# A change to a kernel

A Trainium2 kernel in raw Bass. Each change is traced through the code before it is run; then its result is given, and at the end why.

## The inputs

From the reference program:

~~~python
D_MODEL = 1024
BATCH = 1
SEQ = 256
DEPTH = 1
DEC_BATCH = 8
DEC_SEQ = 4
PAST_LEN = 2048
PAGE_SIZE = 128
D_RNN = D_MODEL
N_GATE_BLOCKS = 8
GATE_BLOCK = D_RNN // N_GATE_BLOCKS
CONV_A_WIDTH = 4
RG_C = 8.0
D_CONF = D_MODEL
CONF_WIDTH = 31
N_EXPERTS = 32
TOP_K = 4
D_EXPERT = D_MODEL
SWIGLU_LIMIT = 7.0
SWIGLU_ALPHA = 1.702
EPS = 1e-6
D_IN = D_RNN + 2 * D_CONF + 2 * D_MODEL
kernel_name = 'hawk_conformer_moe_parallel_step'
_drawn_inputs = setup_inputs
def setup_inputs(seed: int = 0) -> dict:
    key = jax.random.key(seed)
    ks = jax.random.split(key, 40)
    f32 = jnp.float32
    nrm = lambda k, shape, s: jax.random.normal(k, shape, f32) * s
    L = DEPTH
    lam_u = jax.random.uniform(ks[10], (L, D_RNN), f32, minval=0.9, maxval=0.999)
    lam_s = lam_u ** (1.0 / RG_C)
    return {
        'x_prompt': nrm(ks[0], (BATCH, SEQ, D_MODEL), 1.0),
        'x_sample': nrm(ks[1], (DEC_BATCH, DEC_SEQ, D_MODEL), 1.0),
        'state_conv_a': nrm(ks[2], (L, DEC_BATCH, CONV_A_WIDTH - 1, D_RNN), 1.0),
        'state_h': nrm(ks[3], (L, DEC_BATCH, D_RNN), 0.5),
        'state_conf': nrm(ks[4], (L, DEC_BATCH, CONF_WIDTH - 1, D_CONF), 0.5),
        'g_mix': 1.0 + nrm(ks[5], (L, D_MODEL), 0.02),
        'w_in': nrm(ks[6], (L, D_MODEL, D_IN), D_MODEL ** -0.5),
        'w_conv_a': nrm(ks[7], (L, CONV_A_WIDTH, D_RNN), CONV_A_WIDTH ** -0.5),
        'b_conv_a': nrm(ks[8], (L, D_RNN), 0.02),
        'w_rg_a': nrm(ks[9], (L, N_GATE_BLOCKS, GATE_BLOCK, GATE_BLOCK), GATE_BLOCK ** -0.5),
        'b_rg_a': nrm(ks[11], (L, D_RNN), 0.02),
        'w_rg_x': nrm(ks[12], (L, N_GATE_BLOCKS, GATE_BLOCK, GATE_BLOCK), GATE_BLOCK ** -0.5),
        'b_rg_x': nrm(ks[13], (L, D_RNN), 0.02),
        'rg_lambda': jnp.log(lam_s) - jnp.log1p(-lam_s),
        'w_conf_dw': nrm(ks[14], (L, CONF_WIDTH, D_CONF), CONF_WIDTH ** -0.5),
        'b_conf_dw': nrm(ks[15], (L, D_CONF), 0.02),
        'g_conf_ln': 1.0 + nrm(ks[16], (L, D_CONF), 0.02),
        'b_conf_ln': nrm(ks[17], (L, D_CONF), 0.02),
        'w_conf_pw': nrm(ks[18], (L, D_CONF, D_MODEL), D_CONF ** -0.5),
        'b_conf_pw': nrm(ks[19], (L, D_MODEL), 0.02),
        'w_out': nrm(ks[20], (L, D_MODEL, D_MODEL), D_MODEL ** -0.5),
        'g_ffn': 1.0 + nrm(ks[21], (L, D_MODEL), 0.02),
        'w_router': nrm(ks[22], (L, D_MODEL, N_EXPERTS), D_MODEL ** -0.5),
        'b_router': nrm(ks[23], (L, N_EXPERTS), 0.01),
        'w_gate': nrm(ks[24], (L, N_EXPERTS, D_MODEL, D_EXPERT), D_MODEL ** -0.5),
        'b_gate': nrm(ks[25], (L, N_EXPERTS, D_EXPERT), 0.02),
        'w_up': nrm(ks[26], (L, N_EXPERTS, D_MODEL, D_EXPERT), D_MODEL ** -0.5),
        'b_up': nrm(ks[27], (L, N_EXPERTS, D_EXPERT), 0.02),
        'w_down': nrm(ks[28], (L, N_EXPERTS, D_EXPERT, D_MODEL), D_EXPERT ** -0.5),
        'b_down': nrm(ks[29], (L, N_EXPERTS, D_MODEL), 0.02),
        'g_final': 1.0 + nrm(ks[30], (D_MODEL,), 0.02),
    }
def setup_inputs(seed=0):
    import zlib
    import numpy as np
    out = dict(_drawn_inputs(seed))
    spreads = {}
    factors = {'b_rg_a': 12.833,
     'b_conf_ln': 3.131,
     'b_router': 3.109,
     'b_gate': 6.605,
     'b_up': 8.0,
     'b_down': 6.285,
     'g_final': 21.28,
     'b_rg_x': 5.056}
    for name, (base, spread) in spreads.items():
        noise = np.random.default_rng([zlib.crc32(name.encode()), seed]).standard_normal(out[name].shape)
        drawn = base * np.exp(spread * noise) if base else spread * noise
        out[name] = __import__('jax').numpy.asarray(drawn.astype(out[name].dtype))
    for name, factor in factors.items():
        out[name] = (out[name] * factor).astype(out[name].dtype)
    return out
~~~

## The kernel

This version passes the check below. Parts that the changes do not touch are left out, as marked.

~~~python
from contextlib import ExitStack
import numpy as np
import concourse.bass as bass
from concourse import mybir
from concourse.alu_op_type import AluOpType as ALU
ACT = mybir.ActivationFunctionType
F32 = mybir.dt.float32
BF16 = mybir.dt.bfloat16
I32 = mybir.dt.int32
AX_X = mybir.AxisListType.X
P = 128
D = 1024
NT = D // P
T_P = 256
SEQS, STEPS = 8, 4
T_S = SEQS * STEPS
T = T_P + T_S
TILES = 3
T_PAD = TILES * P
KA, KC = 4, 31
HA, HC = KA - 1, KC - 1
E = 32
CAP = 64
EPS = 1e-6
RG_C = 8.0
LIMIT, ALPHA = 7.0, 1.702
W_DW, W_CA, B_CA, B_RA, B_RX, LAM, B_DW, G_LN, B_LN, B_PW = 0, 31, 35, 36, 37, 38, 39, 40, 41, 42
N_PAR = 43
SLOTS = 6
KQ = NT // 2
SLOT = 4096
MIX_CHUNKS = 14
EARLY = 8
AHEAD = 5
TILE_ORDER = (2, 0, 1)
BK_GU, BK_D, BK_X, BK_SEL, BK_HT, BK_OUT = 0, 2, 3, 4, 5, 6
BANKS = 7
OUT_BANKS = (BK_OUT, BK_GU, BK_SEL)
# ... lines 39 to 63 left out
JOBS = mixer_jobs()
JOB = {name: j for j, (name, _) in enumerate(JOBS)}
def emptied_before(j, who):
    return sum(w == who for _, w in JOBS[:j + 1])
def build(nc, A, O):
    with ExitStack() as ctx:
        def sb(name, shape, dt=F32):
            return ctx.enter_context(nc.sbuf_tensor(name, shape, dt))
        def sem(name):
            return ctx.enter_context(nc.semaphore(name))
        ring = sb("ring", [P, SLOTS, SLOT])
        acc = sb("acc", [P, TILES, D])
# ... lines 76 to 80 left out
        g_ffn = sb("g_ffn_c", [P, NT])
        ident = sb("ident", [P, P])
# ... lines 83 to 89 stand in the diff
        ones_h = sb("ones_h", [P, P], BF16)
        h0 = sb("h0", [P, NT, SEQS])
        stat = sb("stat", [P, 8 * TILES])
# ... lines 93 to 103 left out
        at = [0]
# ... lines 105 to 148 left out
        at[0] = 0
        h_tok = take(SLOT)[:, 0:TILES * D].rearrange("p (i d) -> p i d", i=TILES)
        h_cm_w = take(NT * T_PAD)
# ... lines 152 to 157 stand in the diff
        x_e_w = take(2 * NT * CAP)
        x_e = x_e_w.rearrange("p (k b s) -> p k b s", b=2, k=NT)
        hid_t_w = take(2 * NT * CAP)
        hid_t = hid_t_w.rearrange("p (b k q s) -> p b k q s", b=2, k=KQ, q=2)
        st_h = hid_t_w[:, 0:D]
        h_rest = hid_t_w[:, 0:D]
        y_e = take(D)
# ... lines 165 to 172 left out
        sel_w = sel_w_w.rearrange("p (i d s) -> p i d s", i=TILES, d=2)
        inv_b = sel_w_w[:, 0:3 * P // 2].bitcast(BF16).rearrange("p (s t) -> p s t", s=3)
        inv_r = sel_w_w[:, 3 * P // 2:3 * P // 2 + P]
        sel_t = take(T_PAD)
        lgr = sel_t[:, 0:TILES * (E + 4)].rearrange("p (i e) -> p i e", i=TILES)
        pick = take(2 * 2 * CAP // 2).bitcast(BF16).rearrange("p (b m s) -> p b m s", b=2, m=2)
# ... lines 179 to 184 left out
        ps = ctx.enter_context(nc.psum_tensor("ps", [P, 8, 512], F32))
# ... lines 186 to 197 left out
        s_part = sem("bias_parts_steps")
        s_btab = sem("bias_tables_ready")
        s_zrow = sem("spare_rows_cleared")
        s_gfin = sem("g_final_row_loaded")
        s_gps = sem("g_final_half_spread")
        s_gsb = sem("g_final_half_in_sbuf")
# ... lines 204 to 210 left out
        used = sem("chunks_used")
        filled = sem("psum_filled")
# ... lines 213 to 219 left out
        s_sq = sem("squares_summed")
        s_ms = sem("mean_squares_ready")
        s_root = sem("roots_ready")
# ... lines 223 to 252 left out
        s_low = sem("h_low_parts_ready")
# ... lines 254 to 267 left out
        s_pickd = sem("down_bias_picks_ready")
        s_xg = sem("piece_inputs_gathered")
        s_xe = sem("piece_inputs_in_sbuf")
        s_gc = sem("gate_clamped")
# ... lines 272 to 278 stand in the diff
        s_htp = sem("hidden_turned")
        s_hts = sem("hidden_t_in_sbuf")
        s_stp = sem("selection_turned")
        s_sts = sem("selection_t_in_sbuf")
# ... lines 283 to 291 stand in the diff
        s_fin = sem("final_rows_ready")
        s_end = sem("results_stored")
        def flat(ap):
            n = len(ap.shape)
            return ap if n == 2 else ap.rearrange({3: "a b c -> (a b) c", 4: "a b c d -> (a b c) d"}[n])
# ... lines 297 to 301 left out
        w_down = A["w_down"][0].rearrange("e (q p k) n -> e q p (k n)", q=2, k=KQ)
        HALF = SLOT // 2
        def cols(t):
            return slice(t // KQ * 512 + t % KQ, (t // KQ + 1) * 512, KQ)
        def slot_half(n, h):
            return ring[:, n % SLOTS, h * HALF:(h + 1) * HALF]
# ... lines 308 to 315 left out
        def d_chunk(e, q):
            past = type(e) is not int or e > AHEAD or (e, q) == (AHEAD, 1)
# ... lines 318 to 323 stand in the diff
            return 32 * (n // SLOTS + 1) - (16 if n % SLOTS == 0 else 0)
        def slot_of(m):
            return (MIX_CHUNKS + m) % SLOTS
# ... lines 327 to 342 left out
        def more_pieces(eng, most, piece, before=None, after=None):
            with eng.If(most > CAP):
                done = eng.alloc_register("pieces_done")
                eng.reg_mov(done, 0)
                with eng.Fori(1, -(-T // CAP)) as r:
                    if before is not None:
                        before(r)
                    with eng.Fori(0, E) as e:
                        count = eng.value_load(counts[0:1, bass.ds(e, 1)], min_val=0, max_val=T)
                        with eng.If(count > r * CAP):
                            piece(e, eng.snap(done), r)
                            eng.reg_add(done, done, 1)
                if after is not None:
                    after()
        with nc.Block() as block:
            @block.sync
            def _(sp):
# ... lines 360 to 453 left out
                most = longest(sp)
# ... lines 455 to 459 left out
                with sp.Fori(EARLY + 2, E) as e:
                    for q in range(4):
# ... lines 462 to 484 stand in the diff
                pool.memset(tri[:], 1.0).then_inc(s_seed, 1)
                pool.memset(ones[:], 1.0 / D).then_inc(s_const, 1)
# ... lines 487 to 496 left out
                pool.tensor_tensor(cntf[:, 0:E], ident[:, 0:E], ident[:, E:2 * E], ALU.add).then_inc(s_seed, 1)
                pool.wait_ge(s_seed, 3)
                pool.tensor_tensor(bias_rows[:], cntf[:, 0:E], ident[:, 2 * E:3 * E], ALU.add).then_inc(s_const, 1)
                pool.wait_ge(s_va[1], 16)
                for name, r, n in (("w_conf_dw", W_DW, KC), ("w_conv_a", W_CA, KA), ("b_conv_a", B_CA, 1),
                                   ("b_rg_a", B_RA, 1), ("b_rg_x", B_RX, 1), ("rg_lambda", LAM, 1), ("b_conf_dw", B_DW, 1),
# ... lines 503 to 509 stand in the diff
                                       A[("b_gate", "b_up", "b_down")[m]][0]).then_inc(s_bias[m], 16)
                def split_bias(m):
                    pool.wait_ge(s_bias[m], 48)
                    for s in range(3):
                        n = (3 - s) * E
                        ins = pool.tensor_copy(bias[0:n, m, :], raw_bias[m][0:n, :])
                        if s == 2:
# ... lines 517 to 527 stand in the diff
                        v = vx[:, cc, HC:HC + T_P]
# ... lines 529 to 549 left out
                        split_bias(c // 2 - 1)
# ... lines 551 to 556 stand in the diff
                pool.tensor_copy(new_cols[:, :, R_VS:R_XP].rearrange("p c (s t) -> p c s t", s=SEQS),
# ... lines 558 to 562 left out
                for c in range(1, NT):
# ... lines 564 to 567 left out
                    pool.tensor_tensor(v_sum, vc[:, 0, :] if c == 1 else v_sum, vc[:, c, :], ALU.add).then_inc(s_vsum, 1)
                for c in range(1, NT):
# ... lines 570 to 572 left out
                    pool.tensor_tensor(v_sq[0], v_sq[0], v_sq[c], ALU.add).then_inc(s_vsq, 1)
# ... lines 574 to 583 stand in the diff
                act.dma_start(g_mix[:], A["g_mix"][0].rearrange("(p k) -> p k", k=NT)).then_inc(s_gain, 16)
                act.dma_start(acc[0:T_S, 2, :], flat(A["x_sample"])).then_inc(s_x[2], 16)
                act.wait_ge(s_const, 1)
                act.activation(stat[:, 8 * TILES - 1:], ones[:, 0:1], ACT.Sqrt)
                def empty(name):
                    act.wait_ge(filled, JOB[name] + 1)
                    return bank(JOB[name])
                def square(i, dst, sums):
                    act.activation(dst, acc[:, i, :], ACT.Square, accum_out=stat[:, sums + i:sums + i + 1]).then_inc(s_sq, 1)
                def root(i, n, means):
                    act.wait_ge(s_ms, n)
                    act.activation(stat[:, means + 3 + i:means + 4 + i], stat[:, means + i:means + i + 1],
                                   ACT.Sqrt).then_inc(s_root, 1)
# ... lines 597 to 770 left out
                def expert(e, b, pair):
                    if b == 0:
                        selection(pair - 1)
                    turned(e - 1, 1 - b)
                    sigmoid(e)
                    if type(e) is not int or e < E - 1:
                        output(e - 1, 1 - b, d_chunk(e - 1, 1))
# ... lines 778 to 837 stand in the diff
                def fill(name):
                    j = JOB[name]
# ... lines 840 to 1069 left out
                def gather_pair(e, half):
                    if half == 0:
                        pe.wait_ge(s_sel, e)
                        if type(e) is int and e == 2:
                            pe.wait_ge(s_split, 2 * TILES)
                            pe.wait_ge(s_low, TILES)
                            pe.wait_ge(s_zrow, 1)
                    pe.wait_ge(s_xe, e + half)
                    gather_half(BK_X, half)
                def gate_up_bias(k, b, m, bk=BK_GU):
                    if m == 0:
                        pe.wait_ge(s_pick, k + 1)
# ... lines 1082 to 1089 stand in the diff
                        for h in range(2):
                            if h == 0 and t == KQ // 2 and halves:
# ... lines 1092 to 1095 left out
                def gate_up_chunk(b, q, slot, fill, bk=BK_GU, last=None, halves=False):
                    pe.wait_ge(landed[slot], fill)
                    gate_up_rows(b, q, ring[:, slot, :], q % 2 == 1 if last is None else last, bk, halves).then_inc(used, 1)
                def gate_up(k, b, slots, fills, spread=None, early_waits=None, paired=True):
                    gate_up_bias(k, b, 0)
                    pe.wait_ge(s_xe, k + (2 - b if paired else 1))
                    for q in range(4):
# ... lines 1103 to 1109 stand in the diff
                def turn_selection(k, g):
# ... lines 1111 to 1116 left out
                def hidden_ready(k):
                    pe.wait_ge(s_hid, k + 1)
                    if not (type(k) is int and k == 0):
                        pe.wait_ge(s_hts, k)
# ... lines 1121 to 1124 left out
                def down_bias(k, b, bk=BK_D):
                    pe.wait_ge(s_hts, k + 1)
                    pe.wait_ge(s_pickd, k + 1)
                    if not (type(k) is int and k == 0):
                        if bk == BK_D:
                            pe.wait_ge(s_y, k)
# ... lines 1131 to 1138 stand in the diff
                            ins = nc.tensor.matmul(ps[h * CAP:(h + 1) * CAP, bk, :], hid_t[:, b, k % KQ, k // KQ, :],
                                                   w[:, h * 512:(h + 1) * 512], start=False, stop=(k == NT - 1))
                    return ins
                def down_chunk(b, q, slot, fill, bk=BK_D):
                    pe.wait_ge(landed[slot], fill)
                    rows = [ring[:, slot, t * D:(t + 1) * D] for t in range(4)]
                    down_rows(b, 4 * q, rows, bk).then_inc(used, 1)
                def down(k, b, slots, fills, gathered=None):
                    for q in range(2):
# ... lines 1148 to 1154 left out
                        elif type(k) is int and (k, q) == (0, 1):
                            pe.wait_ge(s_fdr, 32)
                            pe.wait_ge(landed[slots[q]], fills[q])
                            here = [ring[:, slots[q], t * D:(t + 1) * D] for t in range(2)]
# ... lines 1159 to 1165 stand in the diff
                    if bk is None:
# ... lines 1167 to 1176 stand in the diff
                                                   y_e[:, c * 256:(c + 1) * 256], start=True, stop=True)
                    ins.then_inc(s_sc, 1)
# ... lines 1179 to 1202 left out
                slots, fills = slots_from(0, 7), fills_from(0, 7)
# ... lines 1204 to 1216 left out
                for q in range(2, 4):
                    gate_up_chunk(1, q, slots[3 + q], fills[3 + q], BK_OUT)
                hidden_ready(0)
# ... lines 1220 to 1232 stand in the diff
                            down_bias(EARLY, 1 - b)
                            pe.wait_ge(s_early, 96)
                            down_rows(1 - b, 0, early_down[0:4])
                            gather_pair(e + 1, 1)
                            down_rows(1 - b, 4, early_down[4:]).then_inc(s_dearly, 1)
                        else:
                            down(e - 1, 1 - b, *ring_place(d_chunk, e - 1, 2, since), gathered=e + 1 if b else None)
# ... lines 1240 to 1258 stand in the diff
                hidden_ready(E - 1)
                turn_selection(E - 1, E // 2 - 1)
# ... lines 1261 to 1312 stand in the diff
                    gather(k, 0)
                    gate_up(k, 0, slots_from(N_CHUNKS, 4), fills_from(N_CHUNKS, 4, n), paired=False)
                    hidden_ready(k)
                    turn_selection(k, g)
# ... lines 1317 to 1324 stand in the diff
                def link(ins):
                    steps[0] += 1
                    ins.then_inc(ord_v, 1)
                    dve.wait_ge(ord_v, steps[0])
                def full(name):
                    dve.wait_ge(filled, JOB[name] + 1)
# ... lines 1331 to 1337 left out
                def mean_square(i, n, sums):
                    m = sums + 3 + i
                    dve.wait_ge(s_sq, n)
                    V.tensor_scalar(stat[:, m:m + 1], stat[:, m - 3:m - 2], 1.0 / D, EPS, ALU.mult, ALU.add).then_inc(s_ms, 1)
                def inverse(i, n, sums):
                    m = sums + 3 + i
                    dve.wait_ge(s_root, n if n <= TILES else n + 1)
                    link(V.reciprocal(stat[:, m + 6:m + 7], stat[:, m + 3:m + 4]))
                    return stat[:, m + 6:m + 7]
# ... lines 1347 to 1639 left out
                def hidden(k):
# ... lines 1641 to 1644 left out
                    V.scalar_tensor_tensor(hid, u_e, 1.0, g_e, ALU.add, ALU.mult).then_inc(s_prod, 1)
# ... lines 1646 to 1666 stand in the diff
# ... lines 1667 to 1698 left out
# ... lines 1699 to 1704 stand in the diff
                        add_tile(pair - 1, 0)
# ... lines 1706 to 1736 left out
                def last_add(i, c):
                    g = E // 2 - 1
                    if c == 0:
                        dve.wait_ge(s_sca, i + 1)
# ... lines 1741 to 1768 stand in the diff
                    take_inputs(k, 0)
                    clamp_gate(k, N_CHUNKS + 6 * n + 1)
# ... lines 1771 to 1791 stand in the diff
# ... lines 1792 to 1808 left out
~~~

## The check

Each version is built for the chip and then run in the instruction-level simulator with its race detector on. The run must end, and the outputs must be finite and agree with the reference within bounds. A version can fail by a data race, a semaphore race, a deadlock, NaN or inf, wrong values, a read of memory that it has not written, or a refusal by the build. The simulator fills memory that was never written with NaN and refuses most reads of bytes that still belong to an earlier tile.

## Change 1, to the kernel above

~~~diff
--- before.py
+++ after.py
@@ -83,7 +83,10 @@
         ones = sb("ones", [P, P])
         slot_no = sb("slot_no", [P, CAP])
         bias_rows = sb("bias_rows", [P, E], BF16)
-        bias = sb("bias", [P, 3, D], BF16)
+        bias_w = sb("bias", [P, 3 * D // 2])
+        bias = bias_w[:, :].bitcast(BF16).rearrange("p (m n) -> p m n", m=3)
+        BR = 3 * E
+        gain_row = bias_w[BR:BR + 1, 0:D]
         st_rows = sb("st_rows", [P, D])
         tri = sb("tri", [P, P], BF16)
         tri_s = sb("tri_s", [P, P], BF16)
@@ -152,6 +155,9 @@
         h_cm = h_cm_w.rearrange("p (i k t) -> p i k t", i=TILES, k=NT)
         spare = ws[:, 0:SLOT]
         g_fin = ws[:, SLOT:SLOT + D]
+        acc_s = acc[:, 2, 0:256]
+        g_fin_s = acc[:, 2, 256:512]
+        same_token = acc[:, 2, 512:512 + P]
         w_rg_w = w_rg[:].rearrange("p m c n -> p (m c n)")
         h_split = take(3 * 2 * D // 2).bitcast(BF16).rearrange("p (s i d) -> p s i d", s=3, i=2)
         h_rows = take(D // 2).bitcast(BF16)
@@ -272,7 +278,6 @@
         s_uc = sem("up_clamped")
         s_gu0 = sem("first_gate_up_complete")
         s_dearly = sem("early_down_complete")
-        s_last = sem("last_rows_landed")
         s_sig = sem("gate_sigmoid_ready")
         s_prod = sem("gate_up_product_ready")
         s_hid = sem("hidden_ready")
@@ -283,9 +288,16 @@
         s_y = sem("piece_output_in_sbuf")
         s_sc = sem("output_spread_to_tokens")
         s_add = sem("output_added")
-        s_left = sem("last_left_columns_loaded")
-        s_right = sem("last_right_columns_upper_rows_loaded")
-        s_yb = sem("last_right_columns_in_sbuf")
+        s_lastd = [sem(f"last_down_{n}_loaded") for n in ("upper_half", "fifth_and_sixth_row", "seventh_row", "eighth_row")]
+        s_yl = sem("last_output_left_columns_half_in_sbuf")
+        s_yr = sem("last_output_right_columns_in_sbuf")
+        s_pack = sem("sample_rows_packed")
+        s_same = sem("same_token_matrix_steps")
+        s_gains = sem("packed_gain_ready")
+        s_prem = sem("left_of_tile_1_times_gain")
+        s_dot = sem("sample_squares_summed")
+        s_fr = sem("final_factors_ready")
+        s_fina = sem("final_left_of_tile_1_ready")
         s_sca = sem("last_left_columns_spread")
         s_adda = sem("last_left_columns_added")
         s_sum = sem("output_complete")
@@ -318,6 +330,7 @@
             return 6 * e + 7 + q - later(e, EARLY) - past - (4 if type(e) is int and e == E - 1 else 0)
         N_CHUNKS = d_chunk(E - 1, 1) + 1
         SHORT = d_chunk(0, 1)
+        LAST_ROWS = [[(0, 4)], [(0, 2), (2, 3), (3, 4)]]
         BY_HALVES = range(SLOTS, 2 * SLOTS - 1)
         HALVED = [m for m in BY_HALVES if m != SHORT]
         def mix_landed(n):
@@ -462,23 +475,26 @@
                         load(e, gu_chunk(e, q), slot_of(gu_chunk(EARLY + 2, q)), "gu", q)
                     for q in range(2):
                         load(e - 1, d_chunk(e - 1, q), slot_of(d_chunk(EARLY + 1, q)), "d", q)
-                w_last = A["w_down"][0][E - 1].rearrange("(q p k) n -> q p k n", q=2, k=KQ)
-                for c in range(2):
-                    m = d_chunk(E - 1, c)
+                for q in range(2):
+                    m = d_chunk(E - 1, q)
                     sp.wait_ge(used, m - SLOTS + 1)
-                    for q in range(2):
-                        here = (s_right, s_last)[q] if c else s_left
-                        sp.dma_start(slot_half(MIX_CHUNKS + m, q).rearrange("p (k n) -> p k n", k=KQ),
-                                     w_last[q, :, :, c * 512:(c + 1) * 512]).then_inc(here, 16)
+                    for n, (lo, hi) in enumerate(LAST_ROWS[q]):
+                        sp.dma_start(ring[:, slot_of(m), lo * D:hi * D],
+                                     w_down[E - 1, q, :, lo * D:hi * D]).then_inc(s_lastd[q + n], 16)
                 def load_piece(e, n, r):
                     for q in range(6):
                         load(e, N_CHUNKS + 6 * n + q, slot_of(N_CHUNKS + q), "gu" if q < 4 else "d", q % 4)
-                more_pieces(sp, most, load_piece, after=lambda: sp.wait_ge(s_fin, 2 * TILES))
-                for i in range(TILES):
-                    sp.wait_ge(s_fin, i + 1)
-                    dst = O[0][0, i * P:(i + 1) * P, :] if i < 2 else flat(O[1])
-                    sp.dma_start(dst, h_tok[0:min(P, T - i * P), i, :]).then_inc(s_end, 16)
-                sp.wait_ge(s_end, 48)
+                more_pieces(sp, most, load_piece, after=lambda: sp.wait_ge(s_fin, 8))
+                for c in (1, 0):
+                    sp.wait_ge(s_fin, 2 - c)
+                    sp.dma_start(O[0][0, 0:P, c * 512:(c + 1) * 512], h_tok[:, 0, c * 512:(c + 1) * 512]).then_inc(s_end, 16)
+                sp.wait_ge(s_fin, 3)
+                sp.wait_ge(s_fina, 1)
+                sp.dma_start(O[0][0, P:2 * P, :], h_tok[:, 1, :]).then_inc(s_end, 16)
+                sp.wait_ge(s_fin, 4)
+                for c in range(4):
+                    sp.dma_start(flat(O[1])[:, c * 256:(c + 1) * 256], h_tok[c * T_S:(c + 1) * T_S, 2, 0:256]).then_inc(s_end, 16)
+                sp.wait_ge(s_end, 7 * 16)
             @block.gpsimd
             def _(pool):
                 pool.memset(ident[:], 0.0).then_inc(s_seed, 1)
@@ -503,7 +519,7 @@
                                    ("g_conf_ln", G_LN, 1), ("b_conf_ln", B_LN, 1), ("b_conf_pw", B_PW, 1)):
                     pool.dma_start(par_rows[r:r + n, :], A[name][0] if n > 1 else A[name]).then_inc(s_par, 16)
                 pool.wait_ge(s_scl, NT)
-                pool.memset(bias[:, :, :], 0.0)
+                pool.memset(bias_w[:, :], 0.0).then_inc(s_part, 1)
                 def load_bias(m):
                     for r in range(3):
                         pool.dma_start(raw_bias[m][r * E:(r + 1) * E, :],
@@ -517,11 +533,11 @@
                             ins.then_inc(s_btab, 1)
                             break
                         ins.then_inc(s_part, 1)
-                        pool.wait_ge(s_part, 4 * m + 2 * s + 1)
+                        pool.wait_ge(s_part, 4 * m + 2 * s + 2)
                         n -= E
                         pool.tensor_tensor(raw_bias[m][0:n, :], raw_bias[m][0:n, :], bias[0:n, m, :],
                                            ALU.subtract).then_inc(s_part, 1)
-                        pool.wait_ge(s_part, 4 * m + 2 * s + 2)
+                        pool.wait_ge(s_part, 4 * m + 2 * s + 3)
                 for c in range(0, NT, 2):
                     for cc in (c, c + 1):
                         pool.wait_ge(*((empt_a, EA(f"vb{cc}")) if cc else (s_sg0, 1)))
@@ -551,6 +567,8 @@
                     if c == 2:
                         pool.wait_ge(s_btab, 1)
                         load_bias(2)
+                pool.wait_ge(s_part, 1)
+                pool.dma_start(gain_row, A["g_final"].rearrange("(a d) -> a d", a=1)).then_inc(s_gfin, 16)
                 pool.dma_start(O[7][0][:, 0:HC - STEPS, :], A["state_conf"][0][:, STEPS:HC, :]).then_inc(s_store, 16)
                 pool.wait_ge(s_v, 2 * NT)
                 pool.tensor_copy(new_cols[:, :, 0:HC], vx[:, :, T_P:T_P + HC]).then_inc(s_new, 1)
@@ -574,10 +592,24 @@
                 pool.wait_ge(empt_a, EA("ho1"))
                 pool.dma_start(O[3][0], st_h[0:1, :]).then_inc(s_store, 16)
                 pool.dma_start(O[6][0], st_h[1:1 + SEQS, :]).then_inc(s_store, 16)
-                pool.wait_ge(filled, JOB["ht2b"] + 1)
-                pool.wait_ge(s_sq, TILES + 1)
-                pool.wait_ge(s_low, 1)
-                pool.dma_start(acc[T_S:T_S + 1, 2, :], A["g_final"].rearrange("(a d) -> a d", a=1)).then_inc(s_gfin, 16)
+                pool.wait_ge(s_pack, 1)
+                for n, (a, b) in enumerate(((ident[:, 0:T_S], ident[:, T_S:2 * T_S]),
+                                            (same_token[:, 0:T_S], ident[:, 2 * T_S:3 * T_S]),
+                                            (same_token[:, 0:T_S], ident[:, 3 * T_S:P]))):
+                    if n:
+                        pool.wait_ge(s_same, n)
+                    pool.tensor_tensor(same_token[:, 0:T_S], a, b, ALU.add).then_inc(s_same, 1)
+                pool.wait_ge(s_same, 3)
+                pool.tensor_copy(same_token[:, T_S:P].rearrange("p (c t) -> p c t", c=3),
+                                 same_token[:, 0:T_S].unsqueeze(1).to_broadcast([P, 3, T_S])).then_inc(s_same, 1)
+                pool.wait_ge(s_same, 4)
+                pool.wait_ge(s_gsb, 2)
+                for c in range(4):
+                    r = slice(c * T_S, (c + 1) * T_S)
+                    pool.tensor_copy(g_fin_s[r, :], g_fin[r, c * 256:(c + 1) * 256]).then_inc(s_gains, 1)
+                    pool.wait_ge(s_gains, c + 1)
+                pool.wait_ge(s_adda, 2)
+                pool.tensor_tensor(h_tok[:, 1, 0:512], acc[:, 1, 0:512], g_fin[:, 0:512], ALU.mult).then_inc(s_prem, 1)
                 pool.wait_ge(s_store, N_STORES)
             @block.scalar
             def _(act):
@@ -778,60 +810,66 @@
                 most = longest(act)
                 for e in range(2, EARLY + 2):
                     expert(e, e % 2, e // 2)
+                def gain_half(h):
+                    act.wait_ge(s_gps, h + 1)
+                    act.activation(g_fin[:, h * 512:(h + 1) * 512], ps[:, BK_X, :], ACT.Copy, scale=float(D)).then_inc(s_gsb, 1)
+                for h in range(2):
+                    gain_half(h)
                 with act.Fori(EARLY // 2 + 1, E // 2 - 1) as pair:
                     for b in range(2):
                         expert(pair * 2 + b, b, pair)
-                def gain_half(h):
-                    act.wait_ge(s_gps, h + 1)
-                    act.activation(g_fin[:, h * 512:(h + 1) * 512], ps[:, BK_X, :], ACT.Copy, scale=float(D)).then_inc(s_gsb, 1)
-                expert(E - 2, 0, E // 2 - 1)
-                gain_half(0)
-                expert(E - 1, 1, E // 2 - 1)
-                gain_half(1)
+                for e in range(E - 2, E):
+                    expert(e, e % 2, e // 2)
                 selection(E // 2 - 1)
                 turned(E - 1, 1)
                 output(E - 2, 0, d_chunk(E - 2, 1))
-                def last_output(c, halves, done):
-                    act.wait_ge(used, d_chunk(E - 1, c) + 1)
-                    for h in halves:
-                        ins = act.copy(y_e[CAP:2 * CAP, c * 512 + h * 256:c * 512 + (h + 1) * 256],
-                                       ps[h * CAP:(h + 1) * CAP, (BK_X, BK_D)[c], 0:256])
-                    ins.then_inc(done, 1)
                 act.activation(stat[:, 8 * TILES - 1:], ones[:, 0:1], ACT.Sqrt)
-                last_output(0, (0, 1), s_y)
-                last_output(1, (0,), s_yb)
+                act.wait_ge(used, d_chunk(E - 1, 1) + 1)
+                act.copy(y_e[CAP:2 * CAP, 0:256], ps[0:CAP, BK_X, 0:256]).then_inc(s_y, 1)
+                act.copy(y_e[CAP:2 * CAP, 512:768], ps[CAP:2 * CAP, BK_X, 0:256]).then_inc(s_yr, 1)
                 def piece(e, n, r):
                     sigmoid(E + n)
                     selection(E // 2 + n)
                     turned(E + n, 0)
                     output(E + n, 0, N_CHUNKS + 6 * n + 5)
-                def last_square(i, c):
-                    if c == 0:
-                        act.wait_ge(s_adda, i + 1)
-                    else:
-                        act.wait_ge(s_add, TILES * (E // 2 - 1) + i + 1)
-                    at = (12, 0)[c] + i
-                    ins = act.activation(h_tok[:, i, c * 512:(c + 1) * 512], acc[:, i, c * 512:(c + 1) * 512], ACT.Square,
-                                         accum_out=stat[:, at:at + 1])
-                    if c == 1:
-                        ins.then_inc(s_sq, 1)
-                def last_root(i):
-                    act.wait_ge(s_ms, 2 * TILES + i + 1)
-                    act.activation(stat[:, 6 + i:7 + i], stat[:, 3 + i:4 + i], ACT.Sqrt, scale=1.0 / D).then_inc(s_root, 1)
-                last_square(0, 0)
-                last_square(1, 0)
-                last_square(0, 1)
-                last_square(1, 1)
-                last_root(0)
-                last_square(2, 0)
-                last_root(1)
-                last_square(2, 1)
-                last_root(2)
+                junk_l = h_tok[:, 2, 256:768]
+                def square_left(i):
+                    act.wait_ge(s_adda, i + 1)
+                    if i:
+                        act.wait_ge(s_sq, 2 * TILES + 1)
+                    act.activation(junk_l, acc[:, i, 0:512], ACT.Square, accum_out=stat[:, 12 + i:13 + i]).then_inc(s_sq, 1)
+                def square_right(i):
+                    act.wait_ge(s_add, TILES * (E // 2 - 1) + i + 1)
+                    act.activation(h_tok[:, i, 512:1024], acc[:, i, 512:1024], ACT.Square,
+                                   accum_out=stat[:, i:i + 1]).then_inc(s_sq, 1)
+                def square_samples():
+                    act.activation(h_tok[:, 2, 768:1024], acc_s, ACT.Square, accum_out=stat[:, 15:16]).then_inc(s_sq, 1)
+                def last_root(i, total, squares, means):
+                    act.wait_ge(s_sq, squares)
+                    act.wait_ge(s_ms, means)
+                    act.activation(stat[:, 6 + i:7 + i], total, ACT.Sqrt, scale=1.0 / D, bias=stat[:, 3 + i:4 + i]).then_inc(s_root, 1)
+                square_left(0)
+                square_right(0)
+                square_left(1)
+                last_root(0, stat[:, 0:1], 2 * TILES + 2, 2 * TILES + 2)
+                square_right(1)
+                last_root(1, stat[:, 1:2], 2 * TILES + 4, 2 * TILES + 3)
+                act.wait_ge(s_add, TILES * (E // 2))
+                square_samples()
+                act.wait_ge(s_fr, 2)
+                act.wait_ge(s_prem, 1)
+                act.activation(h_tok[:, 1, 0:512], h_tok[:, 1, 0:512], ACT.Copy, scale=stat[:, 10:11]).then_inc(s_fina, 1)
+                act.wait_ge(s_dot, 1)
+                last_root(2, ps[:, BK_HT, 0:1], 2 * TILES + 5, 2 * TILES + 1)
                 def norm_again():
                     act.wait_ge(s_sum, 1)
-                    for i in range(TILES):
-                        square(i, h_tok[:, i, :], 0)
-                        root(i, 3 * TILES + i + 1, 3)
+                    for i in range(2):
+                        act.activation(h_tok[:, i, :], acc[:, i, :], ACT.Square, accum_out=stat[:, i:i + 1]).then_inc(s_sq, 1)
+                    square_samples()
+                    for i in range(2):
+                        last_root(i, stat[:, i:i + 1], 3 * TILES + 5, 2 * TILES + 3)
+                    act.wait_ge(s_dot, 2)
+                    last_root(2, ps[:, BK_HT, 0:1], 3 * TILES + 5, 2 * TILES + 3)
                 more_pieces(act, most, piece, after=norm_again)
             @block.tensor
             def _(pe):
@@ -1082,8 +1120,8 @@
                     if not (type(k) is int and k < 2):
                         pe.wait_ge((s_gc, s_uc)[m], k)
                     for h in range(2):
-                        nc.tensor.matmul(ps[h * CAP:(h + 1) * CAP, bk + m, :], pick[:, b, 0, :],
-                                         bias[:, m, h * 512:(h + 1) * 512], start=True, stop=False)
+                        nc.tensor.matmul(ps[h * CAP:(h + 1) * CAP, bk + m, :], pick[0:BR, b, 0, :],
+                                         bias[0:BR, m, h * 512:(h + 1) * 512], start=True, stop=False)
                 def gate_up_rows(b, q, w, last=False, bk=BK_GU, halves=False):
                     w = w.rearrange("p (k n) -> p k n", k=KQ)
                     for t in range(KQ):
@@ -1103,7 +1141,7 @@
                         if q == 2:
                             gate_up_bias(k, b, 1)
                         gate_up_chunk(b, q, slots[q], fills[q])
-                        if spread is not None and q < TILES:
+                        if spread is not None and q < (TILES if early_waits is not None else TILES - 1):
                             if q == TILES - 1:
                                 early_waits()
                             spread(q)
@@ -1131,8 +1169,8 @@
                         else:
                             pe.wait_ge(s_xe, k + 1)
                     for h in range(2):
-                        nc.tensor.matmul(ps[h * CAP:(h + 1) * CAP, bk, :], pick[:, b, 1, :],
-                                         bias[:, 2, h * 512:(h + 1) * 512], start=True, stop=False)
+                        nc.tensor.matmul(ps[h * CAP:(h + 1) * CAP, bk, :], pick[0:BR, b, 1, :],
+                                         bias[0:BR, 2, h * 512:(h + 1) * 512], start=True, stop=False)
                 def down_rows(b, k0, rows, bk=BK_D):
                     for k, w in enumerate(rows, k0):
                         for h in range(2):
@@ -1159,7 +1197,7 @@
                             down_rows(b, 4, here + first_down_rows).then_inc(used, 1)
                         else:
                             down_chunk(b, q, slots[q], fills[q])
-                def spread_tile(k, g, i, rows=P, bk=None):
+                def spread_tile(k, g, i, bk=None):
                     if i == 0:
                         pe.wait_ge(s_y, k + 1)
                         pe.wait_ge(s_sts, g + 1)
@@ -1167,10 +1205,10 @@
                         bk = BK_OUT
                         if not (type(g) is int and g == 0 and i == 0):
                             pe.wait_ge(s_add, TILES * g + i)
-                    if i < 2 or rows < P:
+                    if i < 2:
                         for h in range(2):
-                            ins = nc.tensor.matmul(ps[:, bk + h, :], sel_t[0:rows, i * P:(i + 1) * P],
-                                                   y_e[0:rows, h * 512:(h + 1) * 512], start=True, stop=True)
+                            ins = nc.tensor.matmul(ps[:, bk + h, :], sel_t[:, i * P:(i + 1) * P],
+                                                   y_e[:, h * 512:(h + 1) * 512], start=True, stop=True)
                     else:
                         for c in range(4):
                             ins = nc.tensor.matmul(ps[c * T_S:(c + 1) * T_S, bk, 0:256], sel_t[:, 2 * P:T],
@@ -1220,13 +1258,18 @@
                 turn_hidden(0)
                 down(0, 0, *ring_place(d_chunk, 0, 2, None), 2)
                 def expert(e, b, pair, since=None):
+                    last = type(e) is int and e == E - 1
                     gate_up(e, b, *ring_place(gu_chunk, e, 4, since),
                             (lambda i: spread_tile(e - 2, pair - 1, i)) if b else None,
-                            (lambda: hidden_ready(e - 1)) if b else None)
+                            (lambda: hidden_ready(e - 1)) if b and not last else None)
                     if b == 0:
                         hidden_ready(e - 1)
                         turn_selection(e - 1, pair - 1)
+                    if last:
+                        hidden_ready(e - 1)
                     turn_hidden(e - 1)
+                    if last:
+                        spread_tile(e - 2, pair - 1, 2)
                     if type(e) is not int or e < E - 1:
                         if type(e) is int and e - 1 == EARLY:
                             gather_pair(e + 1, 0)
@@ -1240,19 +1283,17 @@
                 most = longest(pe)
                 for e in range(2, EARLY + 2):
                     expert(e, e % 2, e // 2)
+                pe.wait_ge(s_gfin, 16)
+                pe.wait_ge(s_xe, EARLY + 4)
+                for h in range(2):
+                    nc.tensor.matmul(ps[:, BK_X, :], ones[BR:BR + 1, :], gain_row[:, h * 512:(h + 1) * 512],
+                                     start=True, stop=True).then_inc(s_gps, 1)
+                    pe.wait_ge(s_gsb, h + 1)
                 with pe.Fori(EARLY // 2 + 1, E // 2 - 1) as pair:
                     for b in range(2):
                         expert(pair * 2 + b, b, pair, pair * 2 + (b - (EARLY + 2)))
-                def spread_gain(h):
-                    if h:
-                        pe.wait_ge(s_gsb, h)
-                    nc.tensor.matmul(ps[:, BK_X, :], ones[T_S:T_S + 1, :], acc[T_S:T_S + 1, 2, h * 512:(h + 1) * 512],
-                                     start=True, stop=True).then_inc(s_gps, 1)
-                expert(E - 2, 0, E // 2 - 1)
-                pe.wait_ge(s_gfin, 16)
-                spread_gain(0)
-                expert(E - 1, 1, E // 2 - 1)
-                spread_gain(1)
+                for e in range(E - 2, E):
+                    expert(e, e % 2, e // 2)
                 slots, fills = ring_place(d_chunk, E - 2, 2, None)
                 down_bias(E - 2, 0)
                 down_chunk(0, 0, slots[0], fills[0])
@@ -1261,52 +1302,35 @@
                 turn_hidden(E - 1)
                 down_chunk(0, 1, slots[1], fills[1])
                 slots, fills = ring_place(d_chunk, E - 1, 2, None)
-                last_ps = (BK_X, BK_D)
-                def last_down(c, q):
-                    w = ring[:, slots[c], q * HALF:(q + 1) * HALF].rearrange("p (k n) -> p k n", k=KQ)
-                    for k in range(KQ):
-                        for h in range(2):
-                            ins = nc.tensor.matmul(ps[h * CAP:(h + 1) * CAP, last_ps[c], 0:256], hid_t[:, 1, k, q, :],
-                                                   w[:, k, h * 256:(h + 1) * 256], start=False, stop=(q == 1 and k == KQ - 1))
-                    return ins
-                def last_bias(c):
-                    for h in range(2):
-                        at = c * 512 + h * 256
-                        nc.tensor.matmul(ps[h * CAP:(h + 1) * CAP, last_ps[c], 0:256], pick[:, 1, 1, :],
-                                         bias[:, 2, at:at + 256], start=True, stop=False)
+                down_bias(E - 1, 1, BK_X)
+                for q in range(2):
+                    for n, (lo, hi) in enumerate(LAST_ROWS[q]):
+                        pe.wait_ge(s_lastd[q + n], 16)
+                        ins = down_rows(1, KQ * q + lo, [ring[:, slots[q], t * D:(t + 1) * D] for t in range(lo, hi)], BK_X)
+                    ins.then_inc(used, 1)
                 def last_spread(i, c):
                     n = min(P, T - i * P)
                     ins = nc.tensor.matmul(ps[0:n, OUT_BANKS[i] + c, :], sel_t[:, i * P:i * P + n],
                                            y_e[:, c * 512:(c + 1) * 512], start=True, stop=True)
                     ins.then_inc((s_sca, s_sc)[c], 1)
-                pe.wait_ge(s_hts, E)
-                pe.wait_ge(s_pickd, E)
-                pe.wait_ge(s_xe, E)
-                pe.wait_ge(s_gsb, 2)
-                last_bias(0)
-                pe.wait_ge(s_left, 32)
-                for q in range(2):
-                    ins = last_down(0, q)
-                ins.then_inc(used, 1)
-                pe.wait_ge(s_y, E - 1)
-                last_bias(1)
-                pe.wait_ge(s_right, 16)
-                last_down(1, 0)
-                pe.wait_ge(s_last, 16)
-                last_down(1, 1).then_inc(used, 1)
                 pe.wait_ge(s_gc, E)
                 pe.wait_ge(s_uc, E)
                 pe.wait_ge(s_add, TILES * (E // 2 - 1))
                 pe.wait_ge(s_hts, E)
                 pe.wait_ge(s_sts, E // 2)
                 pe.wait_ge(s_y, E)
+                pe.wait_ge(s_yl, 1)
                 last_spread(0, 0)
+                pe.wait_ge(s_yr, 2)
+                last_spread(0, 1)
                 last_spread(1, 0)
-                pe.wait_ge(s_yb, 2)
-                last_spread(0, 1)
                 last_spread(1, 1)
-                last_spread(2, 0)
-                last_spread(2, 1)
+                spread_tile(E - 1, E // 2 - 1, 2, bk=BK_SEL)
+                def sum_samples(squares):
+                    pe.wait_ge(s_same, 4)
+                    pe.wait_ge(s_sq, squares)
+                    nc.tensor.matmul(ps[:, BK_HT, 0:1], same_token, stat[:, 15:16], start=True, stop=True).then_inc(s_dot, 1)
+                sum_samples(2 * TILES + 5)
                 def piece(e, n, r):
                     k, g = E + n, E // 2 + n
                     pe.wait_ge(s_add, TILES * g)
@@ -1317,8 +1341,8 @@
                     turn_hidden(k)
                     down(k, 0, slots_from(N_CHUNKS + 4, 2), fills_from(N_CHUNKS + 4, 2, n))
                     for i in range(TILES):
-                        spread_tile(k, g, i, rows=CAP)
-                more_pieces(pe, most, piece)
+                        spread_tile(k, g, i)
+                more_pieces(pe, most, piece, after=lambda: sum_samples(3 * TILES + 5))
             @block.vector
             def _(dve):
                 steps = [0]
@@ -1646,21 +1670,19 @@
                     dve.wait_ge(s_prod, k + 1)
                     dve.wait_ge(s_sig, k + 1)
                     V.tensor_tensor(hid, hid, sig_e, ALU.mult).then_inc(s_hid, 1)
-                def add_tile(g, i, bk=BK_OUT, whole=False):
+                def add_tile(g, i, bk=BK_OUT):
                     dve.wait_ge(s_sc, TILES * g + (i + 1))
                     if not (type(g) is int and g == 0):
                         dve.wait_ge(s_add, TILES * g + (i - TILES + 1))
-                    if i < 2 or whole:
+                    if i < 2:
                         ins = V.tensor_tensor(acc[:, i, :], ps[:, bk:bk + 2, :].rearrange("p h n -> p (h n)"),
                                               acc[:, i, :], ALU.add)
                     else:
-                        for c in range(4):
-                            a = acc[0:T_S, 2, c * 256:(c + 1) * 256]
-                            ins = V.tensor_tensor(a, ps[c * T_S:(c + 1) * T_S, bk, 0:256], a, ALU.add)
+                        ins = V.tensor_tensor(acc_s, ps[:, bk, 0:256], acc_s, ALU.add)
                     ins.then_inc(s_add, 1)
-                def add_output(g, whole=False):
+                def add_output(g):
                     for i in range(TILES):
-                        add_tile(g, i, whole=whole)
+                        add_tile(g, i)
                 dve.wait_ge(s_fac, 1)
                 for h in (1, 0):
                     ks = slice(4 * h, 4 * h + 4)
@@ -1699,6 +1721,13 @@
                 for b in range(2):
                     select(2 + b, b, rank)
                 select_weighted(0, 0, 0, rank)
+                for c in range(1, 4):
+                    src = c if c < 3 else 0
+                    ins = V.tensor_copy(acc[c * T_S:(c + 1) * T_S, 2, 0:256],
+                                        acc[src * T_S:(src + 1) * T_S, 2, c * 256:(c + 1) * 256])
+                link(ins)
+                V.memset(stat[:, 5:6], EPS).then_inc(s_ms, 1)
+                V.memset(acc[:, 2, 256:D], 0.0).then_inc(s_pack, 1)
                 def expert(e, b, pair):
                     adds = b == 1 and not (type(pair) is int and pair == 0)
                     if adds:
@@ -1741,28 +1770,26 @@
                     else:
                         dve.wait_ge(s_sc, TILES * g + i + 1)
                     dve.wait_ge(s_add, TILES * g)
-                    n = min(P, T - i * P)
-                    a = acc[0:n, i, c * 512:(c + 1) * 512]
-                    V.tensor_tensor(a, ps[0:n, OUT_BANKS[i] + c, :], a, ALU.add).then_inc((s_adda, s_add)[c], 1)
-                def last_mean(i):
-                    dve.wait_ge(s_sq, 2 * TILES + i + 1)
-                    V.tensor_scalar(stat[:, 3 + i:4 + i], stat[:, i:i + 1], stat[:, 12 + i:13 + i], D * EPS, ALU.add,
-                                    ALU.add).then_inc(s_ms, 1)
+                    a = acc[:, i, c * 512:(c + 1) * 512]
+                    V.tensor_tensor(a, ps[:, OUT_BANKS[i] + c, :], a, ALU.add).then_inc((s_adda, s_add)[c], 1)
+                def left_mean(i, squares):
+                    dve.wait_ge(s_sq, squares)
+                    V.tensor_scalar(stat[:, 3 + i:4 + i], stat[:, 12 + i:13 + i], 1.0 / D, EPS, ALU.mult, ALU.add).then_inc(s_ms, 1)
                 dve.wait_ge(used, d_chunk(E - 1, 1) + 1)
-                V.tensor_copy(y_e[CAP:2 * CAP, 768:1024], ps[CAP:2 * CAP, BK_D, 0:256]).then_inc(s_yb, 1)
+                V.tensor_copy(y_e[CAP:2 * CAP, 256:512], ps[0:CAP, BK_X, 256:512]).then_inc(s_yl, 1)
+                V.tensor_copy(y_e[CAP:2 * CAP, 768:1024], ps[CAP:2 * CAP, BK_X, 256:512]).then_inc(s_yr, 1)
                 last_add(0, 0)
+                last_add(0, 1)
+                left_mean(0, 2 * TILES + 1)
                 last_add(1, 0)
-                last_add(0, 1)
                 last_add(1, 1)
-                last_mean(0)
-                last_add(2, 0)
-                last_add(2, 1)
-                last_mean(1)
+                add_tile(E // 2 - 1, 2, BK_SEL)
                 def next_ranks(r):
                     dve.wait_ge(s_cnt, r)
                     V.tensor_scalar(rnk2[:, :, :], rnk2[:, :, :], -float(CAP), None, ALU.add).then_inc(s_cnt, 1)
                 def piece(e, n, r):
                     k = E + n
+                    dve.wait_ge(s_fina, 1)
                     dve.wait_ge(s_cnt, r + 1)
                     select(e, 0, rnk2)
                     pick_gate_up(e, 0)
@@ -1771,21 +1798,40 @@
                     clamp_up(k, N_CHUNKS + 6 * n + 3)
                     hidden(k)
                     select_weighted(e, 0, E // 2 + n, rnk2)
-                    add_output(E // 2 + n, True)
-                def norm_rows(i, n):
-                    V.scalar_tensor_tensor(h_tok[:, i, :], acc[:, i, :], inverse(i, n, 0), g_fin, ALU.mult,
-                                           ALU.mult).then_inc(s_fin, 1)
+                    add_output(E // 2 + n)
+                def final_factor(i, roots):
+                    dve.wait_ge(s_root, roots)
+                    V.reciprocal(stat[:, 9 + i:10 + i], stat[:, 6 + i:7 + i]).then_inc(s_fr, 1)
+                def norm_rows(i, cols, factors):
+                    dve.wait_ge(s_fr, factors)
+                    rows = h_tok[:, i, cols]
+                    if i == 2:
+                        V.scalar_tensor_tensor(rows, acc_s, stat[:, 11:12], g_fin_s, ALU.mult, ALU.mult).then_inc(s_fin, 1)
+                    else:
+                        V.scalar_tensor_tensor(rows, acc[:, i, cols], stat[:, 9 + i:10 + i], g_fin[:, cols], ALU.mult,
+                                               ALU.mult).then_inc(s_fin, 1)
                 def norm_again():
-                    dve.wait_ge(s_fin, TILES)
-                    V.memset(stat[:, 12:13], 0.0).then_inc(s_sum, 1)
-                    for i in range(TILES):
-                        mean_square(i, 3 * TILES + i + 1, 0)
-                        norm_rows(i, 3 * TILES + i + 1)
-                dve.wait_ge(s_gsb, 2)
-                norm_rows(0, 2 * TILES + 1)
-                last_mean(2)
-                norm_rows(1, 2 * TILES + 2)
-                norm_rows(2, 2 * TILES + 3)
+                    dve.wait_ge(s_fin, 4)
+                    for i in range(2):
+                        ins = V.memset(stat[:, 3 + i:4 + i], EPS)
+                    ins.then_inc(s_sum, 1)
+                    for n, i in enumerate((0, 1, 2)):
+                        final_factor(i, 3 * TILES + n + 2)
+                        norm_rows(i, slice(0, 256 if i == 2 else D), TILES + n + 1)
+                    dve.wait_ge(s_fin, 7)
+                    V.memset(stat[:, 12:13], 0.0).then_inc(s_fin, 1)
+                LEFT, RIGHT = slice(0, 512), slice(512, D)
+                final_factor(0, 2 * TILES + 2)
+                norm_rows(0, RIGHT, 1)
+                left_mean(1, 2 * TILES + 3)
+                norm_rows(0, LEFT, 1)
+                final_factor(1, 2 * TILES + 3)
+                norm_rows(1, RIGHT, 2)
+                final_factor(2, 2 * TILES + 4)
+                dve.wait_ge(s_gains, 4)
+                norm_rows(2, slice(0, 256), 3)
+                dve.wait_ge(s_stp, E // 2)
+                V.memset(sel_w[:, :, 1, :], 0.0)
                 more_pieces(dve, most, piece, next_ranks, norm_again)
 _INS = ["x_prompt", "x_sample", "state_conv_a", "state_h", "state_conf", "g_mix", "w_in", "w_conv_a", "b_conv_a",
         "w_rg_a", "b_rg_a", "w_rg_x", "b_rg_x", "rg_lambda", "w_conf_dw", "b_conf_dw", "g_conf_ln", "b_conf_ln",
~~~

### Trace

1. The diff, hunk by hunk.
   - `bias` becomes fp32 `bias_w` [P,1536] seen as bf16. `gain_row` is row 96, columns 0:D.
   - `acc_s`, `g_fin_s` and `same_token` are columns 0:256, 256:512 and 512:640 of `acc` tile 2.
   - `s_last`, `s_left`, `s_right` and `s_yb` go. `s_lastd`, `s_yl`, `s_yr`, `s_pack`, `s_same`, `s_gains`, `s_prem`, `s_dot`, `s_fr` and `s_fina` come.
   - SP: last down chunks by rows; seven result stores.
   - Pool: `s_part` shifted by one, gain row DMA, same-token matrix, packed gain, one product.
   - ACT: gain halves after expert 9; new last copies, squares and roots.
   - PE: bias matmuls with K=96, tile 2 spread moved in expert 31, last down into `BK_X`, `sum_samples` into `BK_HT`.
   - DVE: packing of sample rows, whole-quadrant add, new last adds and norms.

2. `s_part`. The memset gives 1. For m=0: the s=0 copy gives 2 (wait 2), the subtract 3 (wait 3), the s=1 copy 4 (wait 4), the subtract 5 (wait 5). For m=1 the first copy gives 6 against `4 * m + 2 * s + 2` = 6. For m=2, 10 against 10. The counts agree. The memset is complete before the DMA through `wait_ge(s_part, 1)`.

3. Does `gain_row` pollute the bias matmuls? It sits on partition 96, and the matmuls read `bias[0:BR]`, partitions 0 to 95. Its own matmul has both operands on partition 96, K=1, a legal row start. `ones` holds 1/D and the evacuation scales by D. Clean.

4. Is `BK_X` free for the gain after expert 9? PE waits `s_xe` at 12. `gate_up(10, 0)` already waits `k + 2` = 12 before its chunks, so the wait demands nothing that PE would not need anyway. PE then waits `s_gsb` 1 and 2, so the next gather finds the bank read. `early_down` is consumed by expert 9 ahead of the gain matmuls; TensorE matmuls complete in program order, so a write to `g_fin` cannot overtake it. Any later user of that piece of `ws` would be in lines left out.

5. Packing. For c=1 the source is `acc[32:64, 2, 256:512]`, for c=2 `acc[64:96, 2, 512:768]`, for c=3 `acc[0:32, 2, 768:1024]`. Do quadrants 1 and 2 hold the sample rows? The printed load fills only `acc[0:T_S, 2, :]`; the residual update is left out. `h_rows` is one [P,D] bf16 buffer beside a three-part `h_split` for two tiles only, and spare rows are cleared. This fits three copies of 32 tokens on three quadrants, and the choice of c below 3, else 0, matches that. It is not shown, so this remains a risk. `link(ins)` waits for the last copy before the memset of 256:D overwrites the sources. Readers of the old rows outside DVE are left out.

6. Pool after `s_pack`. Ident blocks 0+1 give `s_same` 1, then +2 and +3 after waits 1 and 2, then the copy to 32:128 after 3. The result is 1 where two partitions agree modulo 32. `g_fin_s` quadrant c takes gain columns c*256 onward after `s_gsb` 2. `acc_s` quadrant c takes `ps[c*32.., bk, 0:256]`, which `spread_tile` fills with columns c*256. The layouts agree.

7. Expert 31 on PE. With `early_waits` None, tiles 0 and 1 are spread at q=0 and 1; tile 2 follows `hidden_ready(30)` and `turn_hidden(30)`. Could DVE hold `hidden(30)` behind tile 2? The old order also ran `hidden_ready(e-1)` before `spread(2)`. Chunk q=3 depends on loads, not on that add. No cycle appears in the printed lines.

8. Last down. Loads: q=0 uses `s_lastd[0]`; q=1 uses 1, 2, 3 for rows 0:2, 2:3, 3:4. PE waits q+n alike, with k from 0..3, then 4,5, then 6, then 7, and stop at 7. `down_bias(31, 1, BK_X)` waits `s_hts` 32, `s_pickd` 32 and `s_xe` 32, so the bank is free. The two `used` increments match `d_chunk(31,1)+1`.

9. Evacuation of `BK_X`. ACT copies partitions 0:64, columns 0:256, then 64:128, columns 0:256. DVE copies 0:64, columns 256:512, then 64:128, columns 256:512. Both start from the same `used` value. The Trainium skill (PSUM — Partial Sum Buffer) says two engines on one bank and quadrant at once raise a collision, reads against reads included. The old code had ACT on 0:64 and DVE on 64:128 of `BK_D`. Nothing orders the two reads here. Bytes are disjoint and neither writes, so it is no race in the ordinary sense; whether the detector counts two reads as a bank conflict is not shown. The chip hazard is real.

10. Are the copied bytes consumed safely? Columns 0:256 give `s_y` 32, 256:512 `s_yl` 1, and both right quarters `s_yr` 2. PE waits all before the matching spreads. Overwriting `y_e[64:128]` is safe: PE's earlier spreads precede the last `used`.

11. Adds. `s_sc` goes 45, 46, 47, 48; `s_add` likewise; `s_sca` and `s_adda` reach 2. Banks are 6, 7, 0, 1 and `BK_SEL` 4, whose selection was read by `s_sts` 16.

12. Squares and roots. `s_sq`: left0 7, right0 8, left1 9, right1 10, samples 11. `s_ms`: 6, the EPS memset 7, `left_mean(0)` 8, `left_mean(1)` 9. Root 0 waits 8 and 8, root 1 waits 10 and 9, root 2 waits 11 and 7. The old `inverse` offset puts `s_root` at 7 beforehand, so 8, 9 and 10 match `final_factor`. Root = sqrt(right/D + left/D + EPS); samples use the PE total plus EPS in column 5. Formula correct.

13. Cycle check at the tail. DVE `left_mean(0)` needs only left0. ACT's `s_fr` 2 needs root 1, already issued. `s_prem` needs `s_adda` 2. `s_dot` needs samples at 11 and `s_same` 4. Root 2 then frees `final_factor(2)`. It drains.

14. The removed `dve.wait_ge(s_gsb, 2)`: PE waits `s_gsb` 2 before all later work, and DVE has waited on PE's `s_sc` since, so `g_fin` is ordered. `h_tok` row 0 and 1 overwrites of squares follow roots that waited on those squares. Junk lies in tile 2 columns 256:1024, never stored.

15. Stores: `s_fin` 1 right, 2 left, 3 with `s_fina`, 4 samples; total 7*16. With extra pieces, `s_fin` reaches 4+3+1 = 8, `s_sq` 14, `s_root` 13, and the `sel_w` second half is cleared after `s_stp` 16. Counts match.

16. Weighing: every counted semaphore closes and no printed line makes a cycle. The riskiest new access is the paired ACT and DVE read of `BK_X`; its bytes are only read, ordered after the matmuls by `used`. If reads count as a bank conflict, it would be met as B. Second is the source quadrants of the packing, which would give F. A pass is the likelier forecast.

Verdict before the run: it passes the check (chance of passing: 66 in 100).

### Result

The version failed with a data race.

~~~text
PsumBankConflict: PSUM bank conflict (core 0): Activation READ(ps) and the earlier DVE READ(ps) both use PSUM bank 3, partitions 0-31, and nothing orders them: the earlier instruction is DVE instruction #962 and engine Activation is only synchronized with DVE instructions through #961.
Prior Instruction I-5923 : DVE TensorCopy wait:S[chunks_used]>=188 out=[dt.float32@ws_set+1430272:[[22144, 64], [1, 256]]] in=[dt.float32@ps_set+1792:[[4096, 64], [1, 256]]]  update:S[last_output_left_columns_half_in_sbuf]++1
Current Instruction I-1051 : ACT TensorCopy wait:S[chunks_used]>=188 out=[dt.float32@ws_set+1430016:[[22144, 64], [1, 256]]] in=[dt.float32@ps_set+1536:[[4096, 64], [1, 256]]]  update:S[piece_output_in_sbuf]++1
~~~

## Trying a fix

Step 9 found it: the earlier DVE read starting at column 256, counted by `s_yl`, and the ACT read at column 0, counted by `s_y`, share bank 3, partitions 0-31, after `used` 188. A repair must split the engines by quadrant; the copies of partitions 64:128 need it too.

~~~diff
--- before.py
+++ after.py
@@ -827,5 +827,5 @@
                 act.wait_ge(used, d_chunk(E - 1, 1) + 1)
                 act.copy(y_e[CAP:2 * CAP, 0:256], ps[0:CAP, BK_X, 0:256]).then_inc(s_y, 1)
-                act.copy(y_e[CAP:2 * CAP, 512:768], ps[CAP:2 * CAP, BK_X, 0:256]).then_inc(s_yr, 1)
+                act.copy(y_e[CAP:2 * CAP, 256:512], ps[0:CAP, BK_X, 256:512]).then_inc(s_yl, 1)
                 def piece(e, n, r):
                     sigmoid(E + n)
@@ -1777,5 +1777,5 @@
                     V.tensor_scalar(stat[:, 3 + i:4 + i], stat[:, 12 + i:13 + i], 1.0 / D, EPS, ALU.mult, ALU.add).then_inc(s_ms, 1)
                 dve.wait_ge(used, d_chunk(E - 1, 1) + 1)
-                V.tensor_copy(y_e[CAP:2 * CAP, 256:512], ps[0:CAP, BK_X, 256:512]).then_inc(s_yl, 1)
+                V.tensor_copy(y_e[CAP:2 * CAP, 512:768], ps[CAP:2 * CAP, BK_X, 0:256]).then_inc(s_yr, 1)
                 V.tensor_copy(y_e[CAP:2 * CAP, 768:1024], ps[CAP:2 * CAP, BK_X, 256:512]).then_inc(s_yr, 1)
                 last_add(0, 0)
~~~

ACT now reads only partitions 0:64 of `BK_X` and DVE only 64:128, so no quadrant is shared. Each quarter keeps its bytes and semaphore: `s_y` still reaches 32, `s_yl` 1 and `s_yr` 2, the last now from DVE alone, and PE still waits for all of them. No wait is added, and the moved copies stand directly behind the same `used` wait on both engines, so no cycle arises. The remaining risk is a fault further down the new tail, in the squares, the sample sum or the stores, that this stop hid. Chance of passing: 77 in 100.

The patched version passed the check.

The run confirms that the repaired tail passes with ACT on partitions 0:64 of `BK_X` and DVE on 64:128; the patched version was not run on a chip. The patch cures the fault for both pairs of copies and adds no wait. ACT and DVE may still overlap. No run tested the second pair alone, so its need rests on the code. The try's sentence that a repair must split the engines by quadrant is too strict: waits that order the two engines' reads in each shared quadrant would also meet the rule.

## Why change 1 failed

The Trainium skill (PSUM — Partial Sum Buffer) decides it: engines must be kept apart by bank and 32-partition quadrant, reads against reads included, even for disjoint columns. Before the change ACT alone copied the last down result out of `BK_X`, and that in `BK_D` was split with ACT on partitions 0:64 and DVE on 64:128.

On a chip the result could be wrong if the copies overlap: the skill reports wrong data from colliding readers and error 1004.

The trace in hindsight. Step 9 applied the right skill rule and found no order between the copies. It then wrote "whether the detector counts two reads as a bank conflict is not shown". That doubt was weighed towards a pass, although the cited rule includes reads and the step itself called the hazard on the chip real.

Step 9's own remark on the earlier code pointed the same way: there `BK_D` was split by quadrant. The change gave each engine a part of both halves.

Step 16 then discounted the fault because the bytes are "only read". Its order "after the matmuls by `used`" says nothing about ACT against DVE. Its second risk, step 5's packing sources, also stands in the patched version, whose edits do not touch it; that run found no fault there.

To carry over. When a change lets two of TensorE, ACT and DVE access one PSUM bank, list bank and 32-partition quadrants for each unordered pair of accesses, reads included. A pair that shares both needs another bank, another quadrant, one engine for both or an order between the two. A split by columns within one bank and quadrant does not separate them.
